# A change to a kernel

A Trainium2 kernel in raw Bass. Each change is traced through the code before it is run; then its result is given, and at the end why.

## The inputs

From the reference program:

~~~python
D_MODEL = 1024
BATCH = 1
SEQ = 1024
DEPTH = 1
D_LRU = 1024
LRU_HEADS = 16
LRU_BW = D_LRU // LRU_HEADS
RG_C = 8.0
CONV_K = 4
D_SSD = 1024
SSD_HEAD_DIM = 64
SSD_HEADS = D_SSD // SSD_HEAD_DIM
SSD_GROUPS = 4
SSD_STATE = 128
SSD_CHUNK = 128
SSD_CONV_DIM = D_SSD + 2 * SSD_GROUPS * SSD_STATE
D_MIX = D_LRU + D_SSD
IN_COLS = 2 * D_LRU + D_SSD + SSD_CONV_DIM + SSD_HEADS
MOE_GROUPS = 4
EXPERTS_PER_GROUP = 8
N_EXPERTS = MOE_GROUPS * EXPERTS_PER_GROUP
TOP_K = 2
D_EXPERT = 512
MOE_BLOCK = 128
EPS = 1e-6
kernel_name = "hybrid_rglru_ssd_hmoe_trunk"
~~~

The reference program's inputs, by name, type and shape:

~~~text
x: float32 [1, 1024, 1024]
norm_mix: float32 [1, 1024]
w_in: float32 [1, 1024, 5136]
lru_conv_w: float32 [1, 4, 1024]
lru_conv_b: float32 [1, 1024]
lru_wa: float32 [1, 16, 64, 64]
lru_ba: float32 [1, 16, 64]
lru_wx: float32 [1, 16, 64, 64]
lru_bx: float32 [1, 16, 64]
lru_lambda: float32 [1, 1024]
lru_norm: float32 [1, 1024]
ssd_conv_w: float32 [1, 4, 2048]
ssd_conv_b: float32 [1, 2048]
ssd_dt_bias: float32 [1, 16]
ssd_a_log: float32 [1, 16]
ssd_d: float32 [1, 16]
ssd_norm: float32 [1, 1024]
w_out: float32 [1, 2048, 1024]
norm_ffn: float32 [1, 1024]
w_coarse: float32 [1, 1024, 4]
b_coarse: float32 [1, 4]
w_fine: float32 [1, 4, 1024, 8]
b_fine: float32 [1, 4, 8]
w_gate: float32 [1, 32, 1024, 512]
w_up: float32 [1, 32, 1024, 512]
w_down: float32 [1, 32, 512, 1024]
final_norm: float32 [1024]
~~~

## The kernel

This version passes the check below. Parts that the changes do not touch are left out, as marked.

~~~python
from contextlib import ExitStack
import numpy as np
import concourse.bass as bass
from concourse import mybir
F32 = mybir.dt.float32
F32R = mybir.dt.float32r
I32 = mybir.dt.int32
ALU = mybir.AluOpType
ACT = mybir.ActivationFunctionType
AX_X = mybir.AxisListType.X
P = 128
D = 1024
SEQ = 1024
KT = D // P
TT = SEQ // P
# ... lines 16 to 20 left out
NE = MG * EG
# ... lines 22 to 39 left out
CH = KT + DE // P
KD = DE // P
HL = 6
# ... lines 43 to 51 left out
class Steps:
    def __init__(self, eng, sem):
        self.eng, self.sem, self.done, self.turn = eng, sem, 0, None
    def link(self, ins):
        ins.then_inc(self.sem, 1)
        self.done += 1
        self.eng.wait_ge(self.sem, self.done if self.turn is None else self.turn + self.done)
    def begin(self, i, per):
        self.turn, self.first, self.per = i * per, self.done, per
    def end(self, trips):
        assert self.done - self.first == self.per, (self.done - self.first, self.per)
        self.turn, self.done = None, self.first + trips * self.per
def link(eng, ins, sem, value):
    ins.then_inc(sem, 1)
    eng.wait_ge(sem, value)
# ... lines 67 to 69 left out
def overflow_blocks(eng, n_over, body):
    def some(lo, hi):
        with eng.Fori(lo, hi) as o:
# ... lines 73 to 77 left out
def build(nc, a):
    with ExitStack() as ctx:
# ... lines 80 to 88 left out
        ps = ctx.enter_context(nc.psum_tensor("ps", [P, 8, 512], F32))
# ... lines 90 to 93 left out
        ones = sb("ones", [P, P])
# ... lines 95 to 168 left out
        XB, YB, SGH = sb("XB", [P, D]), sb("YB", [P, D]), sb("SGH", [P, 2 * DE])
# ... lines 170 to 173 left out
        late = sb("late", [P, 8, D])
        XBS = [XB[:, :], late[:, 7, :]]
# ... lines 176 to 178 left out
        ring = [ring_gu[:, j, :] if j < KT else ring_dn[:, j - KT, :] for j in range(CH)]
        parts = [t[:, n, :] for t, m in ((split_a, 2), (split_b, 4), (split_c, 6))
                 for n in range(m)]
        WH, WL = parts[0::2], parts[1::2]
# ... lines 183 to 185 left out
        def sems(*names):
            return [sem(n) for n in names]
        const_in, more_in, late_in = sems("const_in", "more_in", "late_in")
        x_in = [sem(f"x_in{t}") for t in range(TT)]
        act_step, dve_step, pool_step = sems("act_step", "dve_step", "pool_step")
        par_done, ones_ready, dg_ready, nm_mm = sems(
            "par_done", "ones_ready", "dg_ready", "nm_mm")
        dev_ready, xn_ready, xt_ready, xh_ready, xl_ready = sems(
            "dev_ready", "xn_ready", "xt_ready", "xh_ready", "xl_ready")
        vr_ready, vt_mm, acs_mm, row_mm, sp_arg, sp_exp, dt_ready, scr_out = sems(
            "vr_ready", "vt_mm", "acs_mm", "row_mm", "sp_arg", "sp_exp", "dt_ready", "scr_out")
        g_in = [sem(f"g_in{k}") for k in range(RAW)]
        g_lo, g_used = sems("g_lo", "g_used")
        tap_x, cv_x, silu_x = sems("tap_x", "cv_x", "silu_x")
        z_act, z_out, tap_u, u_ready, wblk_in, gt_mm, gate_act = sems(
            "z_act", "z_out", "tap_u", "u_ready", "wblk_in", "gt_mm", "gate_act")
        a2_act, m2_ready, sq_act, lru_done, g_act, lru_g, hr_out, sq_l, accl = sems(
            "a2_act", "m2_ready", "sq_act", "lru_done", "g_act", "lru_g", "hr_out", "sq_l",
            "accl")
        l_in = sems("l_in0", "l_in1")
        ea_in = sem("ea_in")
        xp_mm, ts_mm, st_mm, yo_mm, y_mm = sems("xp_mm", "ts_mm", "st_mm", "yo_mm", "y_mm")
        xw_ready, xdt_ready, bt_ready, sm_ready, diff_ready, e_ready, m_ready = sems(
            "xw_ready", "xdt_ready", "bt_ready", "sm_ready", "diff_ready", "e_ready",
            "m_ready")
        yo_used, st_upd, xd_ready, yt_done, comb = sems(
            "yo_used", "st_upd", "xd_ready", "yt_done", "comb")
        hrt_in = [None] + [sem(f"hrt_in{p}") for p in range(1, KT - 1)]
        z_in = sems("z_in0", "z_in1", "z_in2")
        ylh_act, yll_done, yz, sqs, accs, ysh_act, ysl_done = sems(
            "ylh_act", "yll_done", "yz", "sqs", "accs", "ysh_act", "ysl_done")
        pass_mm, last_mm, evac, x2_done, ss_mm, devo = sems(
            "pass_mm", "last_mm", "evac", "x2_done", "ss_mm", "devo")
        h2_ready = sem("h2_ready")
        h2_out = [sem("h2_out0"), sem("h2_out1")]
        lg_mm, lg_done = sems("lg_mm", "lg_done")
        def tiles_of(region):
            at = [0]
            def tile(*dims):
                n = int(np.prod(dims))
                t = region[:, at[0]:at[0] + n]
                at[0] += n
                assert at[0] <= region.shape[1]
                if len(dims) == 2:
                    return t.rearrange("p (a b) -> p a b", b=dims[1])
                if len(dims) == 3:
                    return t.rearrange("p (a b c) -> p a b c", b=dims[1], c=dims[2])
                return t
            return tile
        tile = tiles_of(stay[:, 1024:2048])
        r_M = tile(TT, 2, NE)
        r_rk, r_rid = tile(TT, 2), tile(TT, 2)
        r_cmax, r_m = tile(TT), [tile(TT), tile(TT)]
        r_pos4, r_oh, r_pm = tile(MG), tile(MG), tile(4)
        r_fo, r_f, r_f2, r_pos8, r_o = tile(MG, EG), tile(EG), tile(EG), tile(EG), tile(EG)
        r_sum, r_pre = [tile(NE), tile(NE)], [tile(NE), tile(NE)]
        r_hit = tile(2, NE)
        tile = tiles_of(ring_gu[:, KT - 1, :])
        r_A = [tile(2, P), tile(2, P)]
        r_B = [tile(2, 2, NE), tile(2, 2, NE)]
# ... lines 246 to 252 stand in the diff
        wr_ready, tr0_mm, tr1_mm, x2t0, x2t1 = sems(
            "wr_ready", "tr0_mm", "tr1_mm", "x2t0", "x2t1")
# ... lines 255 to 261 stand in the diff
            sem, ("hi_made", "lo_made", "ch_used", "xb_mm", "xt_hi", "xt_lo", "sg_act",
                  "hid_ready"))
        hidt_mm, ht_hi, ht_lo, yb_act, y_out = map(
            sem, ("hidt_mm", "ht_hi", "ht_lo", "yb_act", "y_out"))
        YL = [(late if t < 3 else ring_gu)[:, 2 * (t % 3):2 * (t % 3) + 2, :]
              for t in range(TT - 2)]
        YL += [ring_dn[:, 0:2, :], ring_dn[:, 2:4, :]]
        FSQ = late[:, 6, :]
        x3_ready, dev3, inv3, scaled, o_early, o_ready, out_done = map(
# ... lines 271 to 278 left out
        s3 = lambda t, n=P: t.rearrange("p (a n) -> p a n", n=n)
# ... lines 280 to 283 left out
        def _(sp):
# ... lines 285 to 402 left out
                    sp.dma_start(nrow, a["nrow"].partition_broadcast(P)).then_inc(late_in, 16)
            sp.wait_ge(pass_mm, 16)
            for j in range(KT - 1):
                sp.dma_start(ring[j], a["moe"][j]).then_inc(wch_in[j], 16)
            for t in range(TT):
                sp.wait_ge(h2_ready, t + 1)
                sp.dma_start(h2_d[P * t:P * (t + 1), :], H2[t % 2]).then_inc(h2_out[t % 2], 16)
            sp.wait_ge(last_mm, TT)
# ... lines 411 to 416 stand in the diff
                    "a p n -> p (a n)")).then_inc(wch_in[j], 16)
            for j in range(KT):
                sp.wait_ge(lo_made, j + 1)
                sp.dma_start(ring[j], a["moe"][CH + j]).then_inc(wch_in[j], 16)
            with sp.Fori(2, NE) as e:
                for j in range(KT):
                    sp.wait_ge(lo_made, e * CH + (GU_AT - CH + j + 1))
                    load(j, e)
                for j in range(KT, CH):
                    sp.wait_ge(lo_made, e * CH + (DN_AT - 2 * CH + j + 1))
                    load(j, e - 1)
            for j in range(KT, CH):
                sp.wait_ge(lo_made, (NE - 1) * CH + DN_AT - CH + j + 1)
                sp.dma_start(ring[j], a["moe"][(NE - 1) * CH + j]).then_inc(wch_in[j], 16)
            sp.wait_ge(ov_ready, 1)
            n_over = sp.value_load(over_i[0:1, 15:16], min_val=0, max_val=MAX_OVER)
            def overflow_block(o):
                e = sp.value_load(over_i[0:1, bass.ds(o, 1)], min_val=0, max_val=NE - 1)
                for j in range(CH):
                    sp.wait_ge(lo_made, o * CH + (OVER_AT - CH + 1 + j))
# ... lines 437 to 450 left out
        def _(pe):
# ... lines 452 to 470 left out
            for h in range(2):
                mm = pe.matmul(ps[:, 6 + h, :], ones[:, :], DG[:, h * 512:(h + 1) * 512],
# ... lines 473 to 488 left out
            for j in range(2 * KT):
# ... lines 490 to 498 left out
                elif j == 2:
# ... lines 500 to 502 left out
                    pe.matmul(ps[:, 5, NS:2 * NS], ones[:, :], sv["s"][:, 0:NS], start=True,
# ... lines 504 to 613 left out
            def sums(acc, bank):
                for t in range(TT):
                    mm = pe.matmul(ps[:, bank, t:t + 1], acc[:, t * P:(t + 1) * P],
                                   ones[:, 0:1], start=True, stop=True)
# ... lines 618 to 656 left out
            def last_quarter(t, q):
# ... lines 658 to 663 left out
                if q == 3:
                    mm.then_inc(last_mm, 1)
            def turn_x2(t, half):
                if half == 0:
                    wait(pe, x2t0, t)
                else:
                    pe.wait_ge(x2_done, t + 1)
                    wait(pe, x2t1, t)
                for k in range(4):
                    col = (4 * half + k) * P
                    mm = pe.transpose(ps[:, 4 + half, k * P:(k + 1) * P],
                                      X2[:, t, col:col + P], ident[:, :])
                mm.then_inc(tr1_mm if half else tr0_mm, 1)
# ... lines 677 to 687 left out
            def ranks(t):
                pe.wait_ge(rk_in, t + 1)
                if t < TT - 1:
                    wait(pe, ab_in, t)
                else:
                    pe.wait_ge(x2_done, TT)
                out = ps[:, rank_bank(t), 0:NE]
                mm = pe.matmul(out, above, r_sum[t % 2], start=True, stop=(t == 0))
                if t > 0:
                    mm = pe.matmul(out, ones[:, :], r_pre[t % 2], start=False, stop=True)
                mm.then_inc(rk_mm, 1)
            def table(t):
                pe.wait_ge(ab_in, t + 1)
                for k in range(2):
                    mm = pe.matmul(ps[:, 7, 0:2 * NE], r_A[t % 2][:, k, :],
                                   r_B[t % 2][:, k, :, :].rearrange("p q e -> p (q e)"),
                                   start=(t == 0 and k == 0), stop=(t == TT - 1 and k == 1))
                mm.then_inc(tab_used, 1)
            pe.wait_ge(evac, 3 * TT)
            pe.wait_ge(late_in, 48)
            for k in range(KT):
                mm = pe.transpose(ps[:, 2 + k // 4, (k % 4) * P:(k % 4 + 1) * P],
                                  nrow[:, k * P:(k + 1) * P], ident[:, :])
            mm.then_inc(nm_mm, 1)
            for t in range(TT):
                if t >= 2:
                    pe.wait_ge(x2_done, t - 1)
# ... lines 715 to 743 stand in the diff
                    mm = pe.matmul(ps[:, 7, 2 * NE:3 * NE], r_A2[:, n, :],
                                   r_B2[:, n, :, :].rearrange("p q e -> p (q e)"),
                                   start=(n == 0), stop=(n == 2 * TT - 1))
                mm.then_inc(ov_mm, 1)
            def turn_rows(buf, loads):
                pe.wait_ge(xb_in[buf], loads * 16)
                for k in range(KT):
                    mm = pe.transpose(ps[:, 2 + k // 4, (k % 4) * P:(k % 4 + 1) * P],
                                      XBS[buf][:, k * P:(k + 1) * P], ident[:, :])
                mm.then_inc(xb_mm, 1)
            def split_product(bank, hi, lo, k, at, slot, last):
                pe.wait_ge(lo_made, at + 1)
                rows = slice(k * P, (k + 1) * P)
                for n, (x, w) in enumerate(((hi, WH), (hi, WL), (lo, WH))):
                    for h in range(2):
                        mm = pe.matmul(ps[:, bank + h, :], x[:, rows],
                                       w[slot % HL][:, h * 512:(h + 1) * 512],
# ... lines 761 to 770 left out
                for k in range(KD):
                    split_product(5, HTH, HTL, k, at + k, slot + k, k == KD - 1)
            def turn_hidden(b):
                pe.wait_ge(hid_ready, b + 1)
                for k in range(KD):
                    mm = pe.transpose(ps[:, 4, k * P:(k + 1) * P], HID[:, k * P:(k + 1) * P],
                                      ident[:, :])
                mm.then_inc(hidt_mm, 1)
# ... lines 779 to 785 stand in the diff
                turn_rows(buf, loads)
# ... lines 787 to 792 stand in the diff
            down(NE - 1, DN_LAST, DN_LAST)
            n_over = pe.value_load(over_i[0:1, 15:16], min_val=0, max_val=MAX_OVER)
            def overflow_block(o):
                gate_up(o + NE, o * CH + OVER_AT, 0)
                turn_hidden(o + NE)
                turn_rows(0, o + (NE // 2 + 2))
                down(o + NE, o * CH + (OVER_AT + KT), KT)
            overflow_blocks(pe, n_over, overflow_block)
        @block.scalar
        def _(act):
# ... lines 803 to 805 left out
            def squares(t):
# ... lines 807 to 809 left out
                act.activation(stat[:, 1, t:t + 1], stat[:, 0, t:t + 1], ACT.Sqrt,
                               bias=eps[:, 0:1], scale=1.0 / D).then_inc(dev_ready, 1)
            def upper(t):
                act.wait_ge(xt_ready, t + 1)
                act.activation(XH[:, :, t * P:(t + 1) * P], s3(pair(2 * (t % 2))), ACT.Copy
# ... lines 815 to 821 left out
            link(act, act.activation(VR, pair(4)[0:NH, :], ACT.Copy), vr_ready, 1)
            act.wait_ge(more_in, 32)
            st.link(act.activation(hrow[:, 1, :], hrow[:, 1, :], ACT.Exp))
            def conv_tile(j):
                act.wait_ge(g_used, AT["xbc", j] + 2)
                link(act, act.activation(xb(j), pair(2 * (j % 2)), ACT.Identity,
                                         bias=param("ssd_cb", j),
                                         scale=param("ssd_cw", 48 + j)), tap_x, j + 1)
# ... lines 830 to 844 left out
            link(act, act.activation(ACS, pair(6)[0:NH, :], ACT.Copy), sp_exp, 5)
# ... lines 846 to 858 left out
            def decay_exp(c):
                for q in range(2):
                    act.wait_ge(diff_ready, 2 * c + q + 1)
                    st.link(act.activation(LQ[q], LQ[q], ACT.Relu, scale=-1.0))
                    act.activation(LQ[q], LQ[q], ACT.Exp, scale=-1.0).then_inc(e_ready, 1)
            def lru_gates(i):
                one = slice(i, i + 1)
                wait(act, lru_g, i)
                for n, g in enumerate((0, 1) if i < Z_LAST else (1, 0)):
# ... lines 868 to 870 left out
                    link(act, act.activation(TI if g else TR, pair(y_bank(i) if g else 6),
                                             ACT.Tanh, bias=prep[:, g, one], scale=0.5),
                         gate_act, 2 * i + n + 1)
                wait(act, accl, i)
                st.link(act.activation(AA, TR, ACT.Exp, bias=prep[:, 2, one],
                                       scale=prep[:, 2, one]))
                st.link(act.activation(TR, TR, ACT.Tanh, bias=prep[:, 3, one],
                                       scale=prep[:, 3, one]))
# ... lines 879 to 883 left out
            def weigh_lru(p):
# ... lines 885 to 891 left out
                act.activation(YLH[:, p, :], HRT[p] if k < KT - 2 else HRR[k % 2], ACT.Copy,
                               scale=param("lru_norm", k)).then_inc(ylh_act, 1)
            def turned_b(i):
                act.wait_ge(ts_mm, i + 1)
                wait(act, st_mm, i)
                act.activation(BT.rearrange("p g n -> p (g n)"), ps[:, 6, :], ACT.Copy
                               ).then_inc(bt_ready, 1)
            def lru_tap(i):
                act.wait_ge(g_used, AT["u", i] + 2)
                wait(act, hr_out, 16 * (i - 1))
                act.activation(HRR[i % 2], pair(y_bank(i)), ACT.Identity,
                               bias=param("lru_cb", i), scale=param("lru_cw", 24 + i)
# ... lines 904 to 926 left out
            def deviation(part, bank, count):
                act.wait_ge(ss_mm, count)
                act.activation(stat[:, 3, part], ps[:, bank, 0:TT], ACT.Sqrt, bias=eps[:, 0:1],
                               scale=1.0 / D).then_inc(devo, 1)
            deviation(slice(0, TT), 7, 1)
            weigh_lru(3)
            for k in range(KT):
# ... lines 934 to 938 left out
                act.activation(YSH[:, k, :], XBX[:, k, :], ACT.Copy,
                               scale=param("ssd_norm", k)).then_inc(ysh_act, 1)
# ... lines 941 to 943 left out
            def turned_x2(t, half):
                act.wait_ge(tr1_mm if half else tr0_mm, t + 1)
                wait(act, lg_mm, t)
                act.activation(H2T[:, 4 * half:4 * half + 4, :], s3(ps[:, 4 + half, :]),
                               ACT.Copy).then_inc(x2t1 if half else x2t0, 1)
            for t in range(TT):
# ... lines 950 to 953 left out
                link(act, act.activation(stat[:, 1, t:t + 1], stat[:, 0, t:t + 1], ACT.Sqrt,
                                         bias=eps[:, 0:1], scale=1.0 / D), dev_ready,
                     TT + t + 1)
                turned_x2(t, 1)
            def to_hi(j, b, at, slot):
                act.wait_ge(wch_in[j], b * 16 + 16)
                if not (isinstance(at, int) and at < HL):
                    act.wait_ge(ch_used, at + (1 - HL))
                act.activation(WH[slot % HL], ring[j], ACT.Copy).then_inc(hi_made, 1)
# ... lines 963 to 967 left out
            def rows_hi(b):
                act.wait_ge(xb_mm, b + 1)
                act.activation(XTH[:, :], pair(2), ACT.Copy).then_inc(xt_hi, 1)
            def hidden_hi(b):
                act.wait_ge(hidt_mm, b + 1)
                act.activation(HTH[:, :], ps[:, 4, :], ACT.Copy).then_inc(ht_hi, 1)
            def rows_out(b, used):
                act.wait_ge(ch_used, used)
# ... lines 976 to 981 stand in the diff
                to_hi(j, 0, j, j)
            act.wait_ge(rt_arg, 1)
            link(act, act.activation(r_exp, r_exp, ACT.Exp), rt_exp, 1)
            act.wait_ge(h2_out[1], 16 * TT // 2)
            rows_hi(0)
            for j in range(HL, KT):
                to_hi(j, 0, j, j)
            gates(0, KT)
# ... lines 990 to 993 left out
            def turn(b, last):
                for j in range(KT // 2, KT):
                    to_hi(j, b, b * CH + (GU_AT + j), GU_AT + j)
                for j in range(KT, CH):
                    to_hi(j, b - 1, b * CH + (DN_AT - CH + j), DN_AT - CH + j)
                gates(b, b * CH + (GU_AT + KT))
                rows_hi(b + 1)
                if not last:
                    for j in range(KT // 2):
                        to_hi(j, b + 1, b * CH + (CH + GU_AT + j), GU_AT + j)
                else:
                    for j in range(KT, CH):
                        to_hi(j, b, DN_LAST - KT + j, DN_LAST - KT + j)
                hidden_hi(b)
                rows_out(b - 1, b * CH + DN_AT)
            turn(1, False)
            with act.Fori(2, NE - 1) as b:
                turn(b, False)
            turn(NE - 1, True)
            n_over = act.value_load(over_i[0:1, 15:16], min_val=0, max_val=MAX_OVER)
            def overflow_block(o):
                for j in range(HL):
                    to_hi(j, o + NE, o * CH + (OVER_AT + j), j)
                rows_out(o + (NE - 1), o * CH + OVER_AT)
                for j in range(HL, KT):
# ... lines 1019 to 1026 left out
            for t in range(TT):
# ... lines 1028 to 1030 left out
                if t % 4 == 3:
                    half = slice(t - 3, t + 1)
                    link(act, act.activation(stat[:, 5, half], stat[:, 4, half], ACT.Sqrt,
                                             bias=eps[:, 0:1], scale=1.0 / D), dev3, t // 4 + 1)
                if t == 3:
                    act.wait_ge(inv3, 1)
                if 3 <= t < 7:
                    act.activation(X2[:, t - 3, :], X2[:, t - 3, :], ACT.Copy,
                                   scale=stat[:, 6, t - 3:t - 2]).then_inc(scaled, 1)
        @block.vector
        def _(dve):
# ... lines 1042 to 1044 left out
            link(dve, dve.memset(ones[:, :], 1.0), ones_ready, 1)
            dve.wait_ge(const_in, 32)
            link(dve, dve.tensor_tensor(
                s3(DG), ident[:, :].unsqueeze(1).to_broadcast([P, KT, P]),
                pv[:, PV["norm_mix"]:PV["norm_mix"] + KT].unsqueeze(2).to_broadcast([P, KT, P]),
                ALU.mult), dg_ready, 1)
            def lower(t):
                dve.wait_ge(xh_ready, t + 1)
                cols = slice(t * P, (t + 1) * P)
                dve.tensor_tensor(XL[:, :, cols], s3(pair(2 * (t % 2))),
                                  XH[:, :, cols].bitcast(F32), ALU.subtract
# ... lines 1056 to 1068 left out
            def softplus_tail(v, e, s, s2, p, out):
                st.link(dve.tensor_scalar(s, e, 2.0, None, ALU.add))
# ... lines 1071 to 1074 left out
                for n in (13, 11, 9, 7, 5, 3):
                    st.link(dve.scalar_tensor_tensor(p, p, 1.0 / n, s2, ALU.add, ALU.mult))
                st.link(dve.scalar_tensor_tensor(p, p, 1.0, s, ALU.add, ALU.mult))
                st.link(dve.tensor_scalar(p, p, 2.0, None, ALU.mult))
                st.link(dve.scalar_tensor_tensor(out, v, 0.0, p, ALU.max, ALU.add))
# ... lines 1080 to 1085 left out
            def conv_taps(acc, bank, w, done, count):
                for back in (1, 2, 3):
                    ins = dve.scalar_tensor_tensor(
                        acc[:, back:], pair(bank)[:, 0:SEQ - back], w(3 - back), acc[:, back:],
                        ALU.mult, ALU.add)
# ... lines 1091 to 1101 left out
            st.link(dve.tensor_tensor(
                th(sv["v"][:, 0:NS]), th(ps[:, 4, 0:NS]),
                hrow[:, 0, :].unsqueeze(1).to_broadcast([P, TT, NH]), ALU.add))
# ... lines 1105 to 1109 left out
            link(dve, dve.scalar_tensor_tensor(
                th(sv["s"][:, 0:NS]), th(dt), -1.0,
                hrow[:, 1, :].unsqueeze(1).to_broadcast([P, TT, NH]), ALU.mult, ALU.mult),
# ... lines 1113 to 1123 left out
            link(dve, dve.tensor_tensor(by_head(sv["p"][:, 0:NS]), by_head(ps[:, 5, NS:2 * NS]),
                                        by_half(colv[:, 0, :, :]), ALU.subtract), sp_arg, 4)
# ... lines 1126 to 1131 left out
            def combine(c, bank):
# ... lines 1133 to 1135 left out
                if c == 0:
                    link(dve, dve.tensor_tensor(y, s3(pair(bank)), y, ALU.add), yt_done, 1)
                    return
                link(dve, dve.tensor_tensor(EAB, s3(pair(bank)), EAB, ALU.add), yt_done, c + 1)
                link(dve, dve.tensor_tensor(y, EAB, y, ALU.add), comb, c)
            def lru_scan(i):
                hr = HRR[i % 2]
                dve.wait_ge(a2_act, i + 1)
                link(dve, dve.scalar_tensor_tensor(A2, A2, 1.0, TR, ALU.add, ALU.mult),
                     m2_ready, i + 1)
                st.link(dve.scalar_tensor_tensor(TI, TI, 1.0, hr, ALU.add, ALU.mult))
                dve.wait_ge(sq_act, i + 1)
                st.link(dve.scalar_tensor_tensor(TI, TI, 0.5, A2, ALU.mult, ALU.mult))
                link(dve, dve.tensor_tensor_scan(hr, AA, TI, 0.0, ALU.mult, ALU.add),
# ... lines 1150 to 1152 left out
            def per_head(table):
                return table.unsqueeze(2).to_broadcast([P, NH, HD])
            def chunk(c):
                dve.wait_ge(xp_mm, c + 1)
                wait(dve, y_mm, c)
                xt = s3(pair(4), HD)
                dve.tensor_tensor(s3(XDT, HD), xt, per_head(colv[:, 1, c, :]), ALU.mult
                                  ).then_inc(xdt_ready, 1)
                if c < TT - 1:
                    wait(dve, st_mm, c)
                    dve.tensor_tensor(s3(XW, HD), xt, per_head(colv[:, 2, c, :]), ALU.mult
                                      ).then_inc(xw_ready, 1)
                dve.wait_ge(ts_mm, c + 1)
                link(dve, dve.tensor_tensor(SM, s3(ps[:, 7, :]), tri[:, :].unsqueeze(1)
                                            .to_broadcast([P, NG, P]), ALU.mult),
                     sm_ready, c + 1)
                for q in range(2):
                    dve.wait_ge(e_ready, 2 * c + q + 1)
                    half = LQ[q].rearrange("p (g k) l -> p g k l", g=NG)
                    dve.tensor_tensor(half, half, SM.unsqueeze(2).to_broadcast([P, NG, 2, P]),
                                      ALU.mult).then_inc(m_ready, 1)
            def state(c):
                if c >= 1:
                    dve.wait_ge(yo_mm, c)
                    dve.wait_ge(ea_in, 32 * c)
                    link(dve, dve.tensor_tensor(EAB, s3(pair(6)), EAB, ALU.mult), yo_used, c)
# ... lines 1179 to 1184 left out
                st.link(dve.tensor_tensor(s3(STATE, HD), s3(STATE, HD),
                                          per_head(decb[:, c, :]), ALU.mult))
                link(dve, dve.tensor_tensor(STATE, STATE, pair(4), ALU.add), st_upd, c + 1)
            def weigh_lru(p):
# ... lines 1189 to 1194 left out
                dve.scalar_tensor_tensor(YLL[p], HRT[p] if k < KT - 2 else HRR[k % 2],
                                         param("lru_norm", k), YLH[:, p, :].bitcast(F32),
                                         ALU.mult, ALU.subtract).then_inc(yll_done, 1)
# ... lines 1198 to 1232 left out
            for k in range(KT):
# ... lines 1234 to 1238 left out
                dve.scalar_tensor_tensor(YSL[:, k, :], XBX[:, k, :], param("ssd_norm", k),
                                         YSH[:, k, :].bitcast(F32), ALU.mult, ALU.subtract
                                         ).then_inc(ysl_done, 1)
            def reduce(out, vals, op):
                st.link(dve.tensor_reduce(out, vals, AX_X, op))
            def first_max(vals, w, mx, pos, out):
                reduce(mx, vals, ALU.max)
                st.link(dve.scalar_tensor_tensor(pos, vals, mx, falling[:, 0:w], ALU.is_equal,
                                                 ALU.mult))
                reduce(r_pm[:, 0:1], pos, ALU.max)
                st.link(dve.tensor_scalar(out, pos, r_pm[:, 0:1], None, ALU.is_equal))
            by_group = lambda v: v.rearrange("p (g e) -> p g e", e=EG)
            def chosen(t, k):
                st.link(dve.tensor_tensor(by_group(r_M[:, t, k, :]),
                                          r_oh.unsqueeze(2).to_broadcast([P, MG, EG]),
                                          r_o.unsqueeze(1).to_broadcast([P, MG, EG]), ALU.mult))
            def first_choice(t):
                lg = LG[:, t, :]
                dve.wait_ge(lg_mm, t + 1)
                link(dve, dve.scalar_tensor_tensor(
                    lg, ps[:, 3 if t % 2 else 6, 0:NR], stat[:, 2, t:t + 1], nrow[:, 2 * D:],
                    ALU.mult, ALU.add), lg_done, t + 1)
                first_max(lg[:, 0:MG], MG, r_cmax[:, t:t + 1], r_pos4, r_oh)
                st.link(dve.tensor_tensor(r_fo, by_group(lg[:, MG:NR]),
                                          r_oh.unsqueeze(2).to_broadcast([P, MG, EG]), ALU.mult))
                reduce(r_f, r_fo.rearrange("p g e -> p e g"), ALU.add)
                first_max(r_f, EG, r_m[0][:, t:t + 1], r_pos8, r_o)
            def second_choice(t):
                chosen(t, 0)
                st.link(dve.scalar_tensor_tensor(r_f2, r_o, -1e30, r_f, ALU.mult, ALU.add))
                first_max(r_f2, EG, r_m[1][:, t:t + 1], r_pos8, r_o)
                chosen(t, 1)
                wait(dve, rk_mm, t)
                link(dve, dve.tensor_tensor(r_sum[t % 2], r_M[:, t, 0, :], r_M[:, t, 1, :],
                                            ALU.add), rk_in, t + 1)
                if t == 0:
                    ins = dve.tensor_copy(r_pre[1], r_sum[0])
                else:
# ... lines 1277 to 1282 stand in the diff
                    dve.tensor_scalar(B[:, k, 0, :], r_M[:, t, k, :], r_rid[:, t, k:k + 1], None,
                                      ALU.mult)
                dve.tensor_scalar(B[:, :, 1, :], r_M[:, t, :, :], r_rid[:, t, 0:1], None,
                                  ALU.mult)
            def placed(t):
                dve.wait_ge(rk_mm, t + 1)
                st.link(dve.tensor_tensor(
                    r_hit, r_M[:, t, :, :], ps[:, rank_bank(t), 0:NE].unsqueeze(1).to_broadcast(
                        [P, 2, NE]), ALU.mult))
                reduce(r_rk[:, t, :], r_hit, ALU.add)
                link(dve, dve.tensor_tensor(
                    r_A[t % 2], iota.unsqueeze(1).to_broadcast([P, 2, P]),
                    r_rk[:, t, :].unsqueeze(2).to_broadcast([P, 2, P]), ALU.is_equal),
                    ab_in, t + 1)
            for m in range(3 * TT):
# ... lines 1298 to 1308 left out
                dve.scalar_tensor_tensor(x2, ps[:, t, :], stat[:, 4, part + t:part + t + 1], x2,
                                         ALU.mult, ALU.add).then_inc(evac, 1)
            dve.wait_ge(late_in, 48)
            dve.wait_ge(nm_mm, 2)
            link(dve, dve.tensor_tensor(wr, wr, s3(pair(2))[:, :, 0:1].to_broadcast([P, KT, NR]),
                                        ALU.mult), wr_ready, 1)
            st.link(dve.tensor_scalar(r_rid, rowid1.rearrange("p (k t) -> p t k", k=2),
                                      -8193.0, None, ALU.add))
# ... lines 1317 to 1329 stand in the diff
                    dve.wait_ge(h2_out[t % 2], 16 * (t // 2))
# ... lines 1331 to 1341 stand in the diff
                tab_i[:, :, 0:NE], ps[:, 7, 0:2 * NE].rearrange("p (q e) -> p q e", q=2), 8192.0,
                None, ALU.add), tab_ready, 1)
            b3 = lambda t, w: t.unsqueeze(2).to_broadcast([P, TT, w])
            dve.tensor_tensor(r_exp[:, 0:TT * MG].rearrange("p (t g) -> p t g", g=MG),
                              LG[:, :, 0:MG], b3(r_cmax, MG), ALU.subtract)
            link(dve, dve.tensor_tensor(r_exp[:, TT * MG:], r_m[1], r_m[0], ALU.subtract),
                 rt_arg, 1)
            def multiples(vals, op, out):
# ... lines 1350 to 1369 stand in the diff
                dve.tensor_tensor(r_A2, iota.unsqueeze(1).to_broadcast([P, n, P]), bn(r_slot, P),
                                  ALU.is_equal)
                st.link(dve.tensor_tensor(r_B2[:, :, 1, :], iota[:, 1:17].unsqueeze(1)
                                          .to_broadcast([P, n, 16]), bn(r_blk, 16),
                                          ALU.is_equal))
                st.link(dve.tensor_tensor(r_B2[:, :, 0, :], r_B2[:, :, 1, :],
                                          bn(flat(r_rid), 16), ALU.mult))
                by_token = r_B2[:, :, 1, :].rearrange("p (t k) e -> p t k e", k=2)
                link(dve, dve.tensor_tensor(by_token, by_token, r_rid[:, :, 0:1].unsqueeze(3)
                                            .to_broadcast([P, TT, 2, 16]), ALU.mult), ov_in, 1)
            def overflow_table():
                dve.wait_ge(rt_exp, 1)
                reduce(r_gw, r_exp[:, 0:TT * MG].rearrange("p (t g) -> p t g", g=MG), ALU.add)
                st.link(dve.scalar_tensor_tensor(r_w1, r_exp[:, TT * MG:], 1.0, r_gw, ALU.add,
                                                 ALU.mult))
                st.link(dve.reciprocal(wts[:, 0, :], r_w1))
                st.link(dve.tensor_tensor(wts[:, 1, :], wts[:, 0, :], r_exp[:, TT * MG:],
                                          ALU.mult))
                st.link(dve.tensor_tensor(r_ge, iota[:, 0:16].unsqueeze(2).to_broadcast(
                    [P, 16, NE]), r_oinc.unsqueeze(1).to_broadcast([P, 16, NE]), ALU.is_ge))
                reduce(over[:, :], r_ge, ALU.add)
                st.link(dve.tensor_scalar(over[:, :], over[:, :], NE - 1.0, None, ALU.min))
                st.link(dve.tensor_copy(over[:, 15:16], r_oinc[:, NE - 1:NE]))
                st.link(dve.tensor_copy(over_i[:, :], over[:, :]))
                dve.wait_ge(ov_mm, 1)
                link(dve, dve.tensor_scalar(
                    tab_i[:, :, NE:NBLK], ps[:, 7, 2 * NE:3 * NE].rearrange(
                        "p (q e) -> p q e", q=2), 8192.0, None, ALU.add), ov_ready, 1)
            def to_lo(j, at, slot):
                dve.wait_ge(hi_made, at + 1)
                dve.tensor_tensor(WL[slot % HL], ring[j], WH[slot % HL].bitcast(F32),
                                  ALU.subtract).then_inc(lo_made, 1)
            def hidden(b):
                dve.wait_ge(sg_act, b + 1)
                dve.tensor_tensor(HID, SG, ps[:, 1, :], ALU.mult).then_inc(hid_ready, 1)
            def rows_lo(b):
                dve.wait_ge(xt_hi, b + 1)
                dve.tensor_tensor(XTL[:, :], pair(2), XTH[:, :].bitcast(F32),
                                  ALU.subtract).then_inc(xt_lo, 1)
            def hidden_lo(b):
# ... lines 1410 to 1426 stand in the diff
                for j in range(KT, CH):
                    to_lo(j, b * CH + (DN_AT - CH + j), DN_AT - CH + j)
                hidden(b)
                rows_lo(b + 1)
                if not last:
                    for j in range(KT // 2):
                        to_lo(j, b * CH + (CH + GU_AT + j), GU_AT + j)
                else:
# ... lines 1435 to 1441 stand in the diff
            def overflow_block(o):
                for j in range(KT):
                    to_lo(j, o * CH + (OVER_AT + j), j)
                for j in range(KT, CH):
                    to_lo(j, o * CH + (OVER_AT + j), j)
                hidden(o + NE)
                hidden_lo(o + NE)
                rows_lo(o + (NE + 1))
            overflow_blocks(dve, n_over, overflow_block)
            for t in range(TT):
                dve.wait_ge(x_in[t], 16 * 3)
                for k in range(2):
                    ins = dve.scalar_tensor_tensor(X2[:, t, :], YL[t][:, k, :],
                                                   wts[:, k, t:t + 1], X2[:, t, :],
                                                   ALU.mult, ALU.add)
# ... lines 1457 to 1470 left out
        def _(pool):
            st = Steps(pool, pool_step)
            one = ones[:, 0:1]
            def split(at):
# ... lines 1475 to 1493 left out
                st.link(pool.tensor_tensor(hi, raw[:, r, :], one.to_broadcast([P, GR]),
                                           ALU.mult))
                pool.tensor_tensor(lo, raw[:, r, :], hi.bitcast(F32), ALU.subtract
                                   ).then_inc(g_lo, 1)
            def decays(c, q):
                pool.wait_ge(l_in[q], 16 * (c + 1))
                pool.tensor_tensor(LQ[q], LQ[q], colv[:, 0, c, KT * q:KT * (q + 1)].unsqueeze(2)
                                   .to_broadcast([P, KT, P]), ALU.subtract
                                   ).then_inc(diff_ready, 1)
            def skip_term(c):
                pool.wait_ge(xp_mm, c + 1)
                y = XBX[:, :, chunk_of(c)]
                pool.tensor_tensor(y, y, pv[:, PV["ssd_d"]:PV["ssd_d"] + KT].unsqueeze(2)
                                   .to_broadcast([P, KT, P]), ALU.mult).then_inc(xd_ready, 1)
            def add_squares(acc, part, first, ready, done, count):
                pool.wait_ge(ready, count)
                if first:
                    ins = pool.tensor_tensor(acc, part, one.to_broadcast([P, D]), ALU.mult)
                else:
                    ins = pool.tensor_tensor(acc, acc, part, ALU.add)
# ... lines 1514 to 1526 left out
                    add_squares(ACCL, AA, i == 1, sq_l, accl, i)
                for n in range(3, 6):
                    split(at + n)
            add_squares(ACCL, AA, False, sq_l, accl, 8)
            for m in range(2, N_W):
                split(N_GR + m)
                k = m - 2
                if k < KT:
# ... lines 1535 to 1550 stand in the diff
                wait(pool, xb_mm, turned)
                st.link(pool.tensor_copy(idx_g[:, buf:buf + 1], tab_i[:, 1, bass.ds(b, 1)]))
                pool.tensor_tensor(pad[:, 0:1], one, one, ALU.mult)
                pool.indirect_dma_start(
                    out=XBS[buf], out_offset=None, in_=h2_d,
                    in_offset=bass.IndirectOffsetOnAxis(ap=idx_g[:, buf:buf + 1], axis=0),
                    bounds_check=SEQ - 1, oob_is_err=False).then_inc(xb_in[buf], 16)
            def scatter(b):
                pool.wait_ge(yb_act, b + 1)
                wait(pool, y_out, b * 16)
                st.link(pool.tensor_copy(idx_s[:, :], tab_i[:, 0, bass.ds(b, 1)]))
                pool.tensor_tensor(pad[:, 1:2], one, one, ALU.mult)
                pool.indirect_dma_start(
                    out=y_d, out_offset=bass.IndirectOffsetOnAxis(ap=idx_s[:, 0:1], axis=0),
                    in_=YB[:, :], in_offset=None, bounds_check=2 * SEQ - 1,
# ... lines 1566 to 1573 stand in the diff
            scatter(0)
            pool.wait_ge(ov_ready, 1)
            with pool.Fori(1, NE // 2 - 1) as i:
                st.begin(i - 1, 4)
                gather(i * 2 + 3, 1, i * 2 + 2)
                scatter(i * 2 - 1)
                gather(i * 2 + 4, 0, i * 2 + 3)
                scatter(i * 2)
            st.end(NE // 2 - 2)
# ... lines 1583 to 1592 left out
            st.turn, st.done = n_over * 2, links
            scatter(n_over + (NE - 1))
            st.turn = None
# ... lines 1596 to 1656 left out
~~~

## The check

Each version is built for the chip and then run in the instruction-level simulator with its race detector on. The run must end, and the outputs must be finite and agree with the reference within bounds. A version can fail by a data race, a semaphore race, a deadlock, NaN or inf, wrong values, a read of memory that it has not written, or a refusal by the build. The simulator fills memory that was never written with NaN and refuses most reads of bytes that still belong to an earlier tile.

## Change 1, to the kernel above

~~~diff
--- before.py
+++ after.py
@@ -246,7 +246,7 @@
         tile = tiles_of(late[:, 0:7, :].rearrange("p a n -> p (a n)"))
         r_exp, r_gw, r_w1 = tile(TT * (MG + 1)), tile(TT), tile(TT)
         r_tmp = tile(TT, 2, NE)
-        r_nov, r_oinc, r_ost = tile(NE), tile(NE), tile(NE)
+        r_cnt, r_nov, r_oinc, r_ost = tile(NE), tile(NE), tile(NE), tile(NE)
         r_J, r_slot, r_os, r_g, r_blk = (tile(2 * TT) for _ in range(5))
         r_A2, r_B2 = tile(2 * TT, P), tile(2 * TT, 2, 16)
         r_ge = tile(16, NE)
@@ -255,7 +255,7 @@
         rt_arg, rt_exp, rk_in, rk_mm, cnt_mm, ab_in, tab_used, tab_ready = sems(
             "rt_arg", "rt_exp", "rk_in", "rk_mm", "cnt_mm", "ab_in", "tab_used", "tab_ready")
         rank_bank = lambda t: 2 if t < TT - 1 else 0
-        ov_in, ov_mm, ov_ready = sems("ov_in", "ov_mm", "ov_ready")
+        ov_in, ov_mm, ov_ready, xb_zero = sems("ov_in", "ov_mm", "ov_ready", "xb_zero")
         wch_in = [sem(f"wch_in{j}") for j in range(CH)]
         xb_in = [sem("xb_in0"), sem("xb_in1")]
         hi_made, lo_made, ch_used, xb_mm, xt_hi, xt_lo, sg_act, hid_ready = map(
@@ -411,6 +411,7 @@
             for j in range(KT, CH):
                 sp.dma_start(ring[j], a["moe"][j]).then_inc(wch_in[j], 16)
             sp.wait_ge(tab_ready, 1)
+            sp.wait_ge(xb_in[0], 16)
             sp.dma_start(ring[KT - 1], a["moe"][KT - 1]).then_inc(wch_in[KT - 1], 16)
             def load(j, e):
                 sp.dma_start(ring[j], a["moe"][bass.ds(e * CH + j, 1)].rearrange(
@@ -715,29 +716,29 @@
                 last_quarter(t, 0)
                 if t >= 1:
                     turn_x2(t - 1, 1)
-                turn_x2(t, 0)
-                if t >= 2:
-                    ranks(t - 2)
                 last_quarter(t, 1)
                 if t >= 1:
                     if t == 1:
                         pe.wait_ge(wr_ready, 1)
                     logits(t - 1, 0)
                     logits(t - 1, 1)
+                turn_x2(t, 0)
                 last_quarter(t, 2)
+                if t >= 2:
+                    ranks(t - 2)
                 if t >= 3:
                     table(t - 3)
                 last_quarter(t, 3)
+            ranks(TT - 2)
+            table(TT - 3)
             logits(TT - 1, 0)
             turn_x2(TT - 1, 1)
             logits(TT - 1, 1)
-            ranks(TT - 2)
-            table(TT - 3)
+            ranks(TT - 1)
             table(TT - 2)
-            ranks(TT - 1)
+            table(TT - 1)
             pe.matmul(ps[:, 1, 0:NE], ones[:, :], r_pre[0], start=True, stop=True
                       ).then_inc(cnt_mm, 1)
-            table(TT - 1)
             def overflow_table():
                 pe.wait_ge(ov_in, 1)
                 for n in range(2 * TT):
@@ -779,7 +780,6 @@
             turn_rows(0, 1)
             gate_up(0, 0, 0)
             turn_rows(1, 1)
-            overflow_table()
             turn_hidden(0)
             def turn(b, buf, loads):
                 gate_up(b, b * CH + GU_AT, GU_AT)
@@ -787,6 +787,7 @@
                 down(b - 1, b * CH + DN_AT - CH + KT, DN_AT - CH + KT)
                 turn_hidden(b)
             turn(1, 0, 2)
+            overflow_table()
             with pe.Fori(1, NE // 2) as i:
                 turn(i * 2, 1, i + 1)
                 turn(i * 2 + 1, 0, i + 2)
@@ -976,6 +977,9 @@
                 wait(act, y_out, b * 16)
                 act.activation(YB[:, :], pair(5), ACT.Copy).then_inc(yb_act, 1)
             act.wait_ge(last_mm, TT)
+            for buf in range(2):
+                act.activation(s3(XBS[buf]), ones[:, :].unsqueeze(1).to_broadcast([P, KT, P]),
+                               ACT.Copy, scale=0.0).then_inc(xb_zero, 1)
             for j in range(HL):
                 if j == HL - 1:
                     act.wait_ge(h2_out[0], 16 * TT // 2)
@@ -1277,6 +1281,7 @@
                     ins = dve.tensor_tensor(r_pre[(t + 1) % 2], r_pre[t % 2], r_sum[t % 2],
                                             ALU.add)
                 st.link(ins)
+            def addends(t):
                 wait(dve, tab_used, t - 1)
                 B = r_B[t % 2]
                 for k in range(2):
@@ -1317,13 +1322,18 @@
             for t in range(TT):
                 if t >= 1:
                     first_choice(t - 1)
+                    second_choice(t - 1)
                 x2 = X2[:, t, 512:D]
                 dve.wait_ge(last_mm, t + 1)
                 link(dve, dve.scalar_tensor_tensor(x2, ps[:, t % 2, :],
                                                    stat[:, 4, TT + t:TT + t + 1],
                                                    x2, ALU.mult, ALU.add), x2_done, t + 1)
                 if t >= 1:
-                    second_choice(t - 1)
+                    addends(t - 1)
+                if t >= 2:
+                    placed(t - 2)
+                if t == TT - 1:
+                    placed(t - 1)
                 dve.wait_ge(dev_ready, TT + t + 1)
                 st.link(dve.reciprocal(stat[:, 2, t:t + 1], stat[:, 1, t:t + 1]))
                 if t >= 2:
@@ -1331,11 +1341,9 @@
                 link(dve, dve.scalar_tensor_tensor(H2[t % 2], X2[:, t, :], stat[:, 2, t:t + 1],
                                                    nrow[:, 0:D], ALU.mult, ALU.mult),
                      h2_ready, t + 1)
-                if t >= 2:
-                    placed(t - 2)
             first_choice(TT - 1)
             second_choice(TT - 1)
-            placed(TT - 2)
+            addends(TT - 1)
             placed(TT - 1)
             dve.wait_ge(tab_used, TT)
             link(dve, dve.tensor_scalar(
@@ -1350,20 +1358,22 @@
                 st.link(dve.tensor_scalar(out, vals, float(P), None, op))
                 for m in range(2, TT):
                     st.link(dve.scalar_tensor_tensor(out, vals, float(P * m), out, op, ALU.add))
+            dve.wait_ge(cnt_mm, 1)
+            st.link(dve.tensor_copy(r_cnt, ps[:, 1, 0:NE]))
             flat = lambda t: t.rearrange("p t k -> p (t k)")
-            dve.wait_ge(cnt_mm, 1)
-            multiples(ps[:, 1, 0:NE], ALU.is_gt, r_nov)
-            st.link(dve.tensor_tensor_scan(r_oinc, ones[:, 0:NE], r_nov, 0.0, ALU.mult, ALU.add))
-            st.link(dve.tensor_tensor(r_ost, r_oinc, r_nov, ALU.subtract))
-            multiples(flat(r_rk), ALU.is_ge, r_J)
-            st.link(dve.scalar_tensor_tensor(r_slot, r_J, -float(P), flat(r_rk), ALU.mult,
-                                             ALU.add))
-            st.link(dve.tensor_tensor(r_tmp, r_M, r_ost.unsqueeze(1).unsqueeze(1).to_broadcast(
-                [P, TT, 2, NE]), ALU.mult))
-            reduce(r_os, r_tmp.rearrange("p t k e -> p (t k) e"), ALU.add)
-            st.link(dve.tensor_tensor(r_os, r_os, r_J, ALU.add))
-            st.link(dve.tensor_scalar(r_g, r_J, 0.0, None, ALU.is_gt))
-            st.link(dve.tensor_tensor(r_blk, r_os, r_g, ALU.mult))
+            def overflow_counts():
+                multiples(r_cnt, ALU.is_gt, r_nov)
+                st.link(dve.tensor_tensor_scan(r_oinc, ones[:, 0:NE], r_nov, 0.0, ALU.mult, ALU.add))
+                st.link(dve.tensor_tensor(r_ost, r_oinc, r_nov, ALU.subtract))
+                multiples(flat(r_rk), ALU.is_ge, r_J)
+                st.link(dve.scalar_tensor_tensor(r_slot, r_J, -float(P), flat(r_rk), ALU.mult,
+                                                 ALU.add))
+                st.link(dve.tensor_tensor(r_tmp, r_M, r_ost.unsqueeze(1).unsqueeze(1).to_broadcast(
+                    [P, TT, 2, NE]), ALU.mult))
+                reduce(r_os, r_tmp.rearrange("p t k e -> p (t k) e"), ALU.add)
+                st.link(dve.tensor_tensor(r_os, r_os, r_J, ALU.add))
+                st.link(dve.tensor_scalar(r_g, r_J, 0.0, None, ALU.is_gt))
+                st.link(dve.tensor_tensor(r_blk, r_os, r_g, ALU.mult))
             def overflow_rows():
                 n = 2 * TT
                 bn = lambda t, w: t.unsqueeze(2).to_broadcast([P, n, w])
@@ -1410,17 +1420,20 @@
                 dve.wait_ge(ht_hi, b + 1)
                 dve.tensor_tensor(HTL[:, :], ps[:, 4, :], HTH[:, :].bitcast(F32),
                                   ALU.subtract).then_inc(ht_lo, 1)
+            for j in range(HL):
+                if j == HL - 1:
+                    dve.wait_ge(h2_out[1], 16 * TT // 2)
+                to_lo(j, j, j)
             rows_lo(0)
-            overflow_rows()
-            dve.wait_ge(lo_made, HL)
+            overflow_counts()
             for j in range(HL, KT):
                 to_lo(j, j, j)
+            overflow_rows()
             hidden(0)
             rows_lo(1)
             for j in range(KT // 2):
                 to_lo(j, CH + GU_AT + j, GU_AT + j)
             hidden_lo(0)
-            overflow_table()
             def turn(b, last):
                 for j in range(KT // 2, KT):
                     to_lo(j, b * CH + (GU_AT + j), GU_AT + j)
@@ -1435,7 +1448,9 @@
                     for j in range(KT, CH):
                         to_lo(j, DN_LAST - KT + j, DN_LAST - KT + j)
                 hidden_lo(b)
-            with dve.Fori(1, NE - 1) as b:
+            turn(1, False)
+            overflow_table()
+            with dve.Fori(2, NE - 1) as b:
                 turn(b, False)
             turn(NE - 1, True)
             n_over = dve.value_load(over_i[0:1, 15:16], min_val=0, max_val=MAX_OVER)
@@ -1535,16 +1550,8 @@
                     if k == 0:
                         pool.wait_ge(yll_done, 1)
                     add_squares(ACCS, ZB[k % 3] if k < KT - 1 else TI, k == 0, sqs, accs, k + 1)
-            def to_lo(j):
-                pool.wait_ge(hi_made, j + 1)
-                pool.tensor_tensor(WL[j], ring[j], WH[j].bitcast(F32), ALU.subtract
-                                   ).then_inc(lo_made, 1)
-            pool.wait_ge(last_mm, TT)
-            st.link(pool.memset(XBS[0], 0.0))
-            st.link(pool.memset(XBS[1], 0.0))
-            for j in range(HL // 2):
-                to_lo(j)
             pool.wait_ge(tab_ready, 1)
+            pool.wait_ge(xb_zero, 2)
             pool.wait_ge(h2_out[0], 16 * TT // 2)
             pool.wait_ge(h2_out[1], 16 * TT // 2)
             def gather(b, buf, turned):
@@ -1566,8 +1573,6 @@
                     oob_is_err=False).then_inc(y_out, 16)
             for b in range(2):
                 gather(b, b, 0)
-            for j in range(HL // 2, HL):
-                to_lo(j)
             for b in range(2, 4):
                 gather(b, b % 2, b - 1)
             gather(4, 0, 3)
~~~

### Trace

1. Hunks in order.
- Line 246: new tile `r_cnt` (NE) in `late[:, 0:7]`.
- Line 255: new semaphore `xb_zero`.
- SP: extra wait `xb_in[0] >= 16` before the load of `ring[KT - 1]`.
- PE tile loop: `turn_x2(t, 0)`, `ranks`, `table` and the count matmul (bank 1) reordered.
- PE: `overflow_table()` (bank 7) moved behind `turn(1, 0, 2)`.
- ACT: zeroes `XBS[0..1]`, increments `xb_zero`.
- DVE: the `r_B` writes become `addends`; `second_choice`, `addends` and `placed` move in the loop.
- DVE: bank 1 copied to `r_cnt`; `overflow_counts`, `overflow_rows`, `overflow_table` deferred; chunks 0 to 5 of `to_lo` taken over from Pool.
- Pool: memsets, `to_lo` and the `last_mm` wait removed; `xb_zero` wait added.

2. Space for `r_cnt`. In elements: 40+8+8, 512, 4·32, 5·16, 2048+512, 512 make 3848 of 7168; the tile assert holds on the printed tiles.

3. Could SP's new wait hang? `xb_in[0]` reaches 16 from `gather(0, 0, 0)`, which needs `tab_ready`, `xb_zero` 2 and both `h2_out` at 64. The H2 stores stand earlier on SP, and `xb_zero` needs `last_mm` and ACT only. Nothing there needs `ring[7]`. As to a second increment meeting the wait: gather 2 waits `xb_mm` 1, which follows PE's own wait for 16, so the first sixteen come from gather 0 alone. `r_A` and `r_B` lie in `ring_gu[:, 7]`, and `tab_ready` still guards them.

4. The DVE and PE loops, as a possible cycle. DVE trip t now runs `second_choice(t-1)` before `x2_done` t+1; it waits `rk_mm >= t-1`, so `ranks(t-2)`. PE runs that in trip t after quarter 2, needing `rk_in >= t-1` (DVE trip t-1) and `ab_in >= t-2` (`placed(t-3)`, DVE trip t-1).
- t=1: `rk_mm` 0, no need of PE ranks.
- t=4: `second_choice(3)` needs `ranks(2)`; that needs `second_choice(2)` and `placed(1)`, both in DVE trip 3. `table(1)` needs `ab_in` 2, also trip 3. `addends(3)` needs `tab_used` 2, tables 0 and 1, issued before quarter 3.
- t=7: `addends(6)` needs tables 0 to 4; `placed(5)` needs `ranks(5)`; `placed(6)` needs `rk_mm` 7. PE issues `ranks(6)` first after its loop, with `rk_in` 7 and `ab_in` 6 already due. No cycle.

5. ACT side. `turned_x2(t, 0)` waits `lg_mm` t, and PE now runs `logits(t-1)` before `turn_x2(t, 0)`; `turned_x2(t-1, 1)` needs `turn_x2(t-1, 1)`, which stands before those logits. The ACT lines 950 to 953 and the logits body are left out; the printed waits agree with the new order.

6. Buffer reuse. `addends(t)` writes `r_B[t%2]` after `tab_used` t-1, so after `table(t-2)`. `placed(6)` writes `r_A[0]`, last read by `table(4)`, covered by `addends(6)`. `addends(7)` waits 6, tables 0 to 5, which covers `r_B[1]` and `r_A[1]`. `table(t)` waits `ab_in` t+1 from `placed(t)`, behind `addends(t)` in DVE's FIFO. `second_choice(7)` writes `r_pre[0]`, last read by `ranks(6)`, and waits `rk_mm` 7.

7. Does the count matmul see `r_pre[0]`? `rk_in` 8 is raised by the `r_sum` instruction, before `r_pre[0]` is written, so `ranks(7)` alone gives no order. The old order got it from `ab_in` 7, because `placed(6)` followed `second_choice(7)`; now it precedes it. The new order puts `table(TT - 1)` first, whose `pe.wait_ge(ab_in, t + 1)` is 8, from `placed(7)`, after the linked `r_pre` write. The order is restored by that move.

8. PSUM banks. The Trainium skill's PSUM page makes simultaneous access of two engines to one bank and quadrant a collision. Bank 2: `ranks(t)` waits `ab_in` t, after `placed(t-1)` read it; `ranks(0)` comes at trip 2, after the `wr_ready` wait. Bank 0: `ranks(7)` waits `x2_done` 8. Bank 1: the count follows that wait too. `gate_up(0)` reuses banks 0 and 1: its first chunk waits `lo_made` 1, now raised by DVE after the linked copy `r_cnt, ps[:, 1, 0:NE]`. Deferring `overflow_counts` is therefore harmless, since it reads the SBUF copy. Banks 2 and 3 for `turn_rows(0, 1)` come after `ab_in` 8, later than the reads of `placed(6)` and `first_choice(7)`.

9. Zeroing on ACT. `ACT.Copy` of finite ones with scale 0.0 yields 0; `[P, KT, P]` matches `s3(XBS[buf])`. It follows `act.wait_ge(last_mm, TT)`, the same condition Pool's memsets had. Pool waits `xb_zero` 2 before gathering, so the DMA writes follow. Pool's dropped `last_mm` wait is implied by that one.

10. `to_lo` of chunks 0 to 5. `WL[5]` is `parts[11]`, the last slice of `split_c`; where H2 lies is left out. Pool formerly waited both `h2_out` before this write. Now DVE waits `h2_out[1]` 64 directly, and `hi_made` 6 implies ACT's wait on `h2_out[0]` before `to_hi(5)`. `hi_made` also implies `wch_in` and `last_mm`. The dropped `dve.wait_ge(lo_made, HL)` kept two producers in count order; DVE is now the only producer, so SP's `lo_made >= j+1` still means chunk j. ACT's chunk 6 needs `ch_used` 1, so PE's first chunk, which needs `lo_made` 1 and `rows_lo(0)`; DVE reaches both before its `to_lo(6)`.

11. Deferred overflow table. PE runs `turn(1, 0, 2)`, then waits `ov_in`, raised by `overflow_rows` before `hidden(0)`. DVE runs its `turn(1, False)` and then waits `ov_mm`; PE's turn 1 needs only DVE turn 1 and gather 2 (`xb_mm` 1). Pool needs `xb_mm` 3 for gather 4, given inside PE turn 1, and `yb_act` 1 for `scatter(0)`, from ACT turn 1. Only then does it wait `ov_ready`. PE's turn 2 needs gather 3, which is issued before that wait. The chain ends.

12. Are the longer-lived tiles overwritten? `r_A2`, `r_B2`, `r_exp` lie in `late[:, 0:7]`; the gathers write `late[:, 7]`, and `YL` is for the end. Where HTH, HTL and XTL lie is left out; the printed lines show no write over them. Bank 7 is untouched by printed turn 1 products (down uses 5 and 6, hidden 4, rows 2 and 3), and the table read preceded `ov_in`. `tab_i[:, :, NE:]` is disjoint from columns 0 to 4 read by early gathers and scatters. `over_i` is loaded on PE, ACT and DVE only after the last turn, which depends on later `lo_made`.

13. Trip counts. DVE runs turn 1, `Fori(2, NE - 1)`, turn 31: blocks 1 to 31 once each, as on ACT. Pool's `Steps` starts its loop from its own `done`, so two fewer links shift nothing.

14. Weighing: no printed line leaves a hazard open. The riskiest access is the count matmul's read of `r_pre[0]`, closed by the `ab_in` 8 wait in `table(TT - 1)`. Next is bank 1 against `gate_up(0)`, closed by the `r_cnt` copy. The remaining doubt is the left-out aliases and logits waits. The forecast is a pass.

Verdict before the run: it passes the check (chance of passing: 83 in 100).

### Result

The version passed the check. It also gave the right result on a Trainium2 chip.

## Why change 1 passed

A near version failed with a data race:

~~~text
RaceCondition: Single-core race (core 0)
READ(late) without proper synchronization with prior op WRITE(late) which is DVE instruction #528, but this READ is only synchronized with DVE instructions through #527.
Prior Instruction I-7833 : DVE TensorCopy wait:S[cnt_mm]>=1 out=[dt.float32@late_set+568:[[8192, 128], [1, 32]]] in=[dt.float32@ps_set+512:[[4096, 128], [1, 32]]] 
[cut]
~~~

From that version to this one:

~~~diff
--- before.py
+++ after.py
@@ -1360,5 +1360,5 @@
                     st.link(dve.scalar_tensor_tensor(out, vals, float(P * m), out, op, ALU.add))
             dve.wait_ge(cnt_mm, 1)
-            dve.tensor_copy(r_cnt, ps[:, 1, 0:NE])
+            st.link(dve.tensor_copy(r_cnt, ps[:, 1, 0:NE]))
             flat = lambda t: t.rearrange("p t k -> p (t k)")
             def overflow_counts():
~~~

The place most easily broken is the new tile `r_cnt`. DVE writes it in `st.link(dve.tensor_copy(r_cnt, ps[:, 1, 0:NE]))` and reads it back in `multiples(r_cnt, ALU.is_gt, r_nov)`, now after six `to_lo` calls and `rows_lo(0)`. `Steps.link` adds an increment to the copy and makes DVE wait for it.

The near version differs only in lacking that `st.link`. Its copy increments nothing, DVE awaits none of its own later increments before the read, and the signals of other engines that it does await there follow none of them, so no DVE wait covers it. The message names that copy as DVE instruction #528, whose prior write is `late_set+568`; 40+8+8+512 = 568 is where `r_cnt` starts. The later read was synchronized only through #527. The cut message does not name the reader; likely it is the first instruction of `multiples`.

The message decides the case: the checker wants a wait or an explicit drain even between a DVE write and DVE's own later read of it. The Vector engine page agrees that the DRAIN does not make a same-engine read-after-write safe, but says that one intervening DVE op removed the measured stale reads. Several intervene here, so harm on a chip is unproved; no chip run of the near version is shown. The old kernel had no such copy: `multiples` read `ps[:, 1, 0:NE]` after `cnt_mm`.

The trace in hindsight. The passing forecast rests mainly on steps 4, 7, 8 and 11, which close the reordered waits. Step 8 mentions the "linked copy", but only to protect bank 1 from `gate_up(0)`. No step asks whether DVE's own read of `r_cnt` needs that link, which is the near version's fault, and step 14 ranks the count matmul first instead.

One wording is too narrow, though true of the direct waits that are printed: step 11, "needs only DVE turn 1 and gather 2". DVE turn 1 itself waits for ACT through `hi_made`, `sg_act`, `xt_hi` and `ht_hi`, and ACT's chunks wait for SP's loads through `wch_in`. The chain still ends.

Steps 5, 10 and 12 rest partly on left-out lines; the pass settles those doubts for the check.

To carry over. When a change copies a PSUM result into an SBUF tile that the same engine reads later, check that before the read that engine awaits, directly or through another engine's signal that follows such a wait, a completion increment of the copy or of a later compute instruction of its own, or drains explicitly; later instructions on that engine whose increments it does not await did not satisfy the race detector here.
